# A change to a kernel

A Trainium2 kernel in raw Bass. Each change is traced through the code before it is run; then its result is given, and at the end why.

## The inputs

From the reference program:

~~~python
D_MODEL = 1024
BATCH = 1
SEQ = 512
DEPTH = 2
MLA_HEADS = 4
MLA_Q_RANK = 256
MLA_KV_RANK = 128
MLA_NOPE = 64
MLA_ROPE = 32
MLA_V = 64
MLA_Q_BLOCK = 128
SC_WIDTH = 256
SC_KERNEL = 3
CF_WIDTH = 256
CF_KERNEL = 31
GQ_HEADS = 4
GQ_KV_HEADS = 2
GQ_HEAD_DIM = 64
WINDOW = 128
BLOCK = 128
ROPE_THETA = 10000.0
N_EXPERTS = 16
EXPERT_FF = 1024
EC_CAPACITY_FACTOR = 2
LN_EPS = 1e-5
RMS_EPS = 1e-6
DEEPNORM_ALPHA = (2 * DEPTH) ** 0.25
DEEPNORM_BETA = (8 * DEPTH) ** -0.25
NEG_INF = -1e30
IN_SPLITS = (MLA_Q_RANK, MLA_KV_RANK, MLA_ROPE,
             SC_WIDTH, SC_WIDTH, SC_WIDTH,
             CF_WIDTH, CF_WIDTH,
             GQ_HEADS * GQ_HEAD_DIM, GQ_KV_HEADS * GQ_HEAD_DIM, GQ_KV_HEADS * GQ_HEAD_DIM)
D_IN = sum(IN_SPLITS)
D_MIX = MLA_HEADS * MLA_V + SC_WIDTH + CF_WIDTH + GQ_HEADS * GQ_HEAD_DIM
kernel_name = "hybrid_parallel_mla_conv_swa_ecmoe_encoder"
_drawn_inputs = setup_inputs
def setup_inputs(seed: int = 0) -> dict:
    key = jax.random.key(seed)
    ks = jax.random.split(key, 24)
    L = DEPTH
    x = jax.random.normal(ks[0], (BATCH, SEQ, D_MODEL), jnp.float32)
    offset = jax.random.randint(ks[1], (BATCH, 1), 0, 1024, dtype=jnp.int32)
    positions = (offset + jnp.arange(SEQ, dtype=jnp.int32)[None, :]).astype(jnp.int32)
    return {
        "x": x,
        "positions": positions,
        "w_in": _normal(ks[2], (L, D_MODEL, D_IN), D_MODEL ** -0.5),
        "q_norm_g": 1.0 + _normal(ks[3], (L, MLA_Q_RANK), 0.02),
        "w_uq": _normal(ks[4], (L, MLA_Q_RANK, MLA_HEADS * (MLA_NOPE + MLA_ROPE)), MLA_Q_RANK ** -0.5),
        "kv_norm_g": 1.0 + _normal(ks[5], (L, MLA_KV_RANK), 0.02),
        "w_ukv": _normal(ks[6], (L, MLA_KV_RANK, MLA_HEADS * (MLA_NOPE + MLA_V)), MLA_KV_RANK ** -0.5),
        "sconv_w": _normal(ks[7], (L, SC_KERNEL, SC_WIDTH), SC_KERNEL ** -0.5),
        "cconv_w": _normal(ks[8], (L, CF_KERNEL, CF_WIDTH), CF_KERNEL ** -0.5),
        "cconv_b": _normal(ks[9], (L, CF_WIDTH), 0.02),
        "cnorm_g": 1.0 + _normal(ks[10], (L, CF_WIDTH), 0.02),
        "cnorm_b": _normal(ks[11], (L, CF_WIDTH), 0.02),
        "sink": _normal(ks[12], (L, GQ_HEADS), 0.5),
        "w_out": _normal(ks[13], (L, D_MIX, D_MODEL), DEEPNORM_BETA * D_MIX ** -0.5),
        "ln1_g": 1.0 + _normal(ks[14], (L, D_MODEL), 0.02),
        "ln1_b": _normal(ks[15], (L, D_MODEL), 0.02),
        "w_router": _normal(ks[16], (L, D_MODEL, N_EXPERTS), D_MODEL ** -0.5),
        "b_router": _normal(ks[17], (L, N_EXPERTS), 0.01),
        "w_gate": _normal(ks[18], (L, N_EXPERTS, D_MODEL, EXPERT_FF), D_MODEL ** -0.5),
        "w_up": _normal(ks[19], (L, N_EXPERTS, D_MODEL, EXPERT_FF), D_MODEL ** -0.5),
        "w_down": _normal(ks[20], (L, N_EXPERTS, EXPERT_FF, D_MODEL), DEEPNORM_BETA * EXPERT_FF ** -0.5),
        "ln2_g": 1.0 + _normal(ks[21], (L, D_MODEL), 0.02),
        "ln2_b": _normal(ks[22], (L, D_MODEL), 0.02),
    }
def setup_inputs(seed=0):
    import zlib
    import numpy as np
    out = dict(_drawn_inputs(seed))
    spreads = {}
    factors = {'q_norm_g': 8.0,
     'kv_norm_g': 8.0,
     'cconv_b': 8.0,
     'cnorm_g': 8.0,
     'cnorm_b': 8.0,
     'sink': 29.314,
     'b_router': 8.0}
    for name, (base, spread) in spreads.items():
        noise = np.random.default_rng([zlib.crc32(name.encode()), seed]).standard_normal(out[name].shape)
        drawn = base * np.exp(spread * noise) if base else spread * noise
        out[name] = __import__('jax').numpy.asarray(drawn.astype(out[name].dtype))
    for name, factor in factors.items():
        out[name] = (out[name] * factor).astype(out[name].dtype)
    return out
~~~

## The kernel

This version passes the check below. Parts that the changes do not touch are left out, as marked.

~~~python
from contextlib import ExitStack
import concourse.bass as bass
import numpy as np
from concourse import mybir
F32 = mybir.dt.float32
F32R = mybir.dt.float32r
I32 = mybir.dt.int32
I16 = mybir.dt.int16
U32 = mybir.dt.uint32
ALU = mybir.AluOpType
ACT = mybir.ActivationFunctionType
AX_X = mybir.AxisListType.X
P = 128
DEPTH, D, S = 2, 1024, 512
KD = D // P
NT = S // P
MLA_H, NOPE, ROPE, VD = 4, 64, 32, 64
QK = NOPE + ROPE
# ... lines 19 to 21 left out
N_EXP, FF, CAP = 16, 1024, 64
PAIRS = N_EXP // 2
LN_EPS, RMS_EPS = 1e-5, 1e-6
ALPHA = (2 * DEPTH) ** 0.25
MLA_SCALE = float(QK) ** -0.5
GQ_SCALE = float(GQ_D) ** -0.5
CF_G, CF_A, KV, GQK, QLAT, GQQ, GQV, KROPE, SC_C, SC_H, SC_B = 0, 2, 4, 5, 6, 8, 10, 11, 12, 14, 16
# ... lines 29 to 34 stand in the diff
OUT_HI = (13, 5, 4, 12)
P_SLOT, PT_SLOT, Q_SLOT, K_SLOT = 0, 1, 2, 3
# ... lines 37 to 49 stand in the diff
        place[kind, n] = (slot, count[slot])
    return order, place, count
LOADS, LOADED, LOADS_OF = ring_loads()
FREED = {}
for _name in [*(("w", n) for n in range(IN_SLOTS)), "attention", "mix", "logits",
              *(("chunk", c) for c in range(PAIRS * PAIR_CHUNKS))]:
    FREED[_name] = len(FREED) + 1
N_FREED = len(FREED)
def freed_before(kind, n):
    if kind == "w":
        slot = n
    elif kind == "wout":
        slot = OUT_RAW[n]
    else:
        slot = TURN[n % TURNS]
        if n >= TURNS:
            return 0, FREED["chunk", JOINED * (n - TURNS) + JOINED - 1]
# ... lines 67 to 74 stand in the diff
                  ("q_g", 2), ("kv_g", 1), ("sink", GQ_H), ("b_router", N_EXP)):
    PAR[_name] = _at
    _at += _n
N_PAR = _at
IDENT, ONES, ROT_A, ROT_D, BAND, FREQ = 0, P, 2 * P, 3 * P, 4 * P, 4 * P + 3 * P
N_CONST = FREQ + 1
# ... lines 81 to 86 left out
def bank_uses():
    order = []
    for place, t in enumerate(TILE_ORDER):
        for half in range(2):
            order.append((("xT", t, half), (4 + 2 * place + half) % 8))
# ... lines 92 to 101 left out
    order += [(("SA", i), i % 4) for i in range(NT * MLA_H)]
    order += [(("TA", i), 5 + i % 2) for i in range(NT * MLA_H)]
    order += [(("YA", 0), 7), (("YA", 1), 4)]
    for t in range(NT):
        order += [(("mix", t, n), (2 * t + n) % 4) for n in range(2)]
        order += [(("x1T", t, half), 4 + half) for half in range(2)]
    order += [(("logits",), 6), (("affT",), 7), (("slotT",), 6)]
    for p in range(PAIRS):
        order += [(("xsT", p, half), 6 + half) for half in range(2)]
        order += [(("G", p, n), n) for n in range(2)] + [(("U", p, n), 2 + n) for n in range(2)]
        order += [(("hT", p, half), 6 + half) for half in range(2)]
        order += [(("O", p, n), 4 + n) for n in range(2)]
        order += [(("Y", p, n, t), 6 + t % 2) for n in range(2) for t in range(NT)]
    place, count = {}, [0] * 8
    for name, bank in order:
        place[name] = (bank, count[bank])
        count[bank] += 1
    return place, count
USES, PER_LAYER = bank_uses()
def trunk(nc, x_in, positions, w_in, w_uq, w_ukv, w_router, params, w_out, ln1, ln2, w_moe,
          consts, iota, out):
    x1_rows = nc.dram_tensor("x1_rows", (S, D), F32, kind="Internal").ap()
    with ExitStack() as ctx:
        def sb(name, shape, dt=F32):
            return ctx.enter_context(nc.sbuf_tensor(name, shape, dt))
        def sem(name):
            return ctx.enter_context(nc.semaphore(name))
        with nc.sbuf_tensor("w_lo_first", [P, 4, SLOT], F32R) as w_lo_first, \
                nc.sbuf_tensor("w_lo_middle", [P, 2, SLOT], F32R) as w_lo_middle, \
                nc.sbuf_tensor("w_lo_last", [P, 3, SLOT], F32R) as w_lo_last, \
                nc.sbuf_tensor("wout_lo", [P, X_HI_SLOT - IN_SLOTS, SLOT], F32R) as wout_lo, \
                nc.sbuf_tensor("x_hi", [P, KD, S], F32R) as x_hi, \
                nc.sbuf_tensor("w_hi", [P, 2, SLOT], F32R) as w_hi:
            pass
        ring = sb("ring", [P, RING, SLOT])
        cst = sb("cst", [P, N_CONST])
# ... lines 138 to 145 stand in the diff
                nc.sbuf_tensor("mix_lo", [P, 8, S], F32R) as mix_lo:
            pass
        work = sb("work", [P, 11 * 1024])
        stat = sb("stat", [P, 216])
        cur = sb("cur", [P, 2], I32)
        slot_i = sb("slot_i", [P, PAIRS], I32)
        x_hi_flat = x_hi[:].rearrange("p k s -> p (k s)")
        w_lo = [part[:, n] for part, size in ((w_lo_first, 4), (w_lo_middle, 2), (w_lo_last, 3)) for n in range(size)]
        wout_hi = [w_lo[n] if n < IN_SLOTS else x_hi_flat[:, (n - X_HI_SLOT) * SLOT:(n - X_HI_SLOT + 1) * SLOT]
# ... lines 155 to 157 left out
        ident = cst[:, IDENT:IDENT + P]
        ones = cst[:, ONES:ONES + P]
        rot_a = cst[:, ROT_A:ROT_A + P]
        rot_d = cst[:, ROT_D:ROT_D + P]
        band = cst[:, BAND:BAND + 3 * P]
        freq = cst[:, FREQ:FREQ + 1]
        def view(flat, at, *shape):
            n = int(np.prod(shape))
            v = flat[:, at:at + n]
            if len(shape) == 2:
# ... lines 168 to 173 stand in the diff
        gv = view(Xf, 3584, NT, 2 * GQ_D)
        csq = view(Xf, 0, 2, S)
        crs = view(Xf, 0, S)
        pt_a = view(ring[:, PT_SLOT], 0, 4, S)
        pt_d = view(ring[:, PT_SLOT], 0, GQ_H, 3 * P)
        p_d = view(ring[:, P_SLOT], 0, GQ_H, 3 * P)
        p_a = view(ring[:, P_SLOT], 0, 4, S)
        d_parts = view(ring[:, P_SLOT], 0, 4, S)
        a_parts = view(ring[:, PT_SLOT], 0, 4, S)
        Qh = view(ring[:, Q_SLOT], 0, MLA_H, S)
        Kh = view(ring[:, K_SLOT], 0, MLA_H, S)
        mix = view(work, 4096, 8, S)
        YA, YB, YC, YD = 0, 2, 4, 6
        qlat = view(work, 8192, 2, S)
        V = view(work, 8192, NT, MLA_H * VD)
        kvlat = view(work, 9216, S)
        gq = view(work, 9728, 2, S)
        gk = view(work, 10752, S)
        sq_kv, sq_q, r_kv, r_q = mix[:, YA], (mix[:, YA + 1], mix[:, YD]), mix[:, YD + 1], mix[:, YA]
# ... lines 193 to 209 stand in the diff
        rstd = stat[:, 56:60]
        nmr = stat[:, 60:64]
        mx, nmx, rs, rinv = (stat[:, 64 + 16 * i:80 + 16 * i] for i in range(4))
        snk = stat[:, 128:144]
        halfgb = stat[:, 144:148]
        nsink, snk_arg = stat[:, 180:184], stat[:, 184:200]
        half_neg = stat[:, 148:149]
        lmax, lsum = stat[:, 152:156], stat[:, 156:160]
# ... lines 218 to 226 stand in the diff
        consts_in, iota_in, pos_in = sem("consts_in"), sem("iota_in"), sem("pos_in")
        x_in_tile = [sem(f"x_in{t}") for t in range(NT)]
        params_in, ln1_in, ln2_in = sem("params_in"), sem("ln1_in"), sem("ln2_in")
        x_hi_ready, w_hi_ready, w_lo0_ready, w_lo_ready, w_last_ready = (
            sem(n) for n in ("x_hi_ready", "w_hi_ready", "w_lo0_ready", "w_lo_ready", "w_last_ready"))
        wout_hi_ready, wout_lo_ready, mix_hi_ready, split_hi, split_ready = (
            sem(n) for n in ("wout_hi_ready", "wout_lo_ready", "mix_hi_ready", "split_hi", "split_ready"))
        small_ready = sem("small_ready")
        x_ready, x_stored, x_back = sem("x_ready"), sem("x_stored"), sem("x_back")
        angles_ready, sines_ready, trig_ready = sem("angles_ready"), sem("sines_ready"), sem("trig_ready")
        sconv_ready = sem("sconv_ready")
        cconv_ready, cdev_ready, csq_ready = sem("cconv_ready"), sem("cdev_ready"), sem("csq_ready")
        rnorm_ready, lat_ready, z_ready, th_ready, yc_ready = (
            sem(n) for n in ("rnorm_ready", "lat_ready", "z_ready", "th_ready", "yc_ready"))
        rope_parts, parts_begun = sem("rope_parts"), sem("parts_begun")
        dmax_ready, dexp_done, dp_ready, pvd_done = (
            sem(n) for n in ("dmax_ready", "dexp_done", "dp_ready", "pvd_done"))
        amax_ready, ap_ready, pva_done = sem("amax_ready"), sem("ap_ready"), sem("pva_done")
        var_ready, rstd_ready = sem("var_ready"), sem("rstd_ready")
        x1_ready, x1_stored, y_init = sem("x1_ready"), sem("x1_stored"), sem("y_init")
        nmr_ready, centred, gained, biased = (sem(n) for n in ("nmr_ready", "centred", "gained", "biased"))
        yd_out = sem("yd_out")
# ... lines 249 to 255 stand in the diff
        def at(lay, per_layer, n):
            return lay * per_layer + n
        def bank_count(name, lay, more):
            bank, nth = USES[name]
            return bank, lay * PER_LAYER[bank] + (nth + more)
        def full(eng, name, lay):
            bank, n = bank_count(name, lay, 1)
            eng.wait_ge(bank_full[bank], n)
        def read_out(eng, name, lay):
            bank, n = bank_count(name, lay, 2)
            eng.wait_ge(bank_free[bank], n)
        def before(eng, name, lay):
            bank, n = bank_count(name, lay, 1)
# ... lines 269 to 271 left out
        def fullsem(name):
            return bank_full[USES[name][0]]
        def freesem(name):
            return bank_free[USES[name][0]]
        class Steps:
            def __init__(self, eng, s):
                self.eng, self.sem, self.n = eng, s, 0
            def did(self, ins):
                ins.then_inc(self.sem, 1)
                self.n += 1
            def wait(self):
                self.eng.wait_ge(self.sem, self.n)
            def restart(self):
                self.eng.drain()
                self.eng.sem_clear(self.sem)
                self.n = 0
        block = ctx.enter_context(nc.Block())
        MIX_ORDER = (YC, YC + 1, YB, YB + 1, YD, YD + 1, YA, YA + 1)
        @block.sync
        def _(sp):
            sp.dma_start(cst[:], consts).then_inc(consts_in, 16)
            for t in TILE_ORDER:
                sp.dma_start(X[:, t], x_in[t * P:(t + 1) * P]).then_inc(x_in_tile[t], 16)
            sp.dma_start(slot_iota[:], iota).then_inc(iota_in, 16)
            for lay in range(DEPTH):
                for kind, n in LOADS:
                    slot, _ = LOADED[kind, n]
                    before_lay, count = freed_before(kind, n)
                    if lay + before_lay >= 0:
                        sp.wait_ge(freed, at(lay + before_lay, N_FREED, count))
                    if kind == "w":
                        sp.dma_start(ring[:, slot], w_in[lay, n]).then_inc(slot_full[slot], 16)
                    elif kind == "wout":
                        sp.dma_start(ring[:, slot], w_out[lay, n]).then_inc(slot_full[slot], 16)
# ... lines 306 to 314 stand in the diff
        @block.tensor
        def _(pe):
            mm = nc.tensor.matmul
            def transposed(name, lay, src, n_blocks, retire=0):
                before(pe, name, lay)
                for c in range(n_blocks):
                    ins = nc.tensor.transpose(B(name)[:, c * P:(c + 1) * P], src[:, c * P:(c + 1) * P], ident)
                    if c == 0 and retire:
                        ins.then_inc(freed, retire)
                ins.then_inc(fullsem(name), 1)
# ... lines 325 to 329 left out
            for lay in range(DEPTH):
                for place, t in enumerate(TILE_ORDER):
                    if lay > 0 and place == 0:
# ... lines 333 to 335 left out
                    for half in range(2):
                        if lay > 0 and place > 0:
                            pe.wait_ge(x_ready, at(lay, 6, 2 * place - 1 + (1 if t == 1 else half)))
                        transposed(("xT", t, half), lay, X[:, t, half * 512:half * 512 + 512], 4)
                def w_parts(n):
                    return [a.rearrange("p (c f) -> p c f", c=KD) for a in (w_hi[:, n % 2], w_lo[n])]
                HI_HI, HI_LO, LO_HI = (0, 0), (0, 1), (1, 0)
                def project(i, *passes):
                    n, fc = i // 2, i % 2
                    hi, lo = w_parts(n)
                    for w, x in passes:
                        first, last = (w, x) == HI_HI, (w, x) == LO_HI
                        if i >= 2 and fc == 0 and first:
                            pe.wait_ge(w_hi_ready, at(lay, IN_SLOTS, n + 1))
                        if i >= 2 and fc == 0 and last:
# ... lines 351 to 354 left out
                        if first:
                            before(pe, ("in", i), lay)
                        for k in range(KD):
                            ins = mm(B(("in", i))[:, :], (hi, lo)[w][:, k, fc * P:(fc + 1) * P], (x_hi, x_lo)[x][:, k, :],
                                     start=(first and k == 0), stop=(last and k == KD - 1))
                            if fc == 0 and i > 0 and first and k == 0:
                                ins.then_inc(freed, 1)
                        if last:
                            ins.then_inc(fullsem(("in", i)), 1)
# ... lines 364 to 367 left out
                for t in range(NT):
                    for half in range(2):
                        read_out(pe, ("xT", t, half), lay)
                for i in range(2):
                    project(i, HI_LO)
# ... lines 373 to 378 stand in the diff
                    mm(B(name)[rows, :], ident[rows, rows], cosines, start=True, stop=False)
                    mm(B(name)[rows, :], turn[rows, rows], sines, start=False, stop=True)\
                        .then_inc(fullsem(name), 1)
                def summed(name, parts):
                    before(pe, name, lay)
                    for n, part in enumerate(parts):
                        ins = mm(B(name)[:, :], ones, part, start=(n == 0), stop=(n == len(parts) - 1))
                    ins.then_inc(fullsem(name), 1)
# ... lines 387 to 403 left out
                r = slice(NOPE, QK)
                def window(n):
                    return max(n - 1, 0), min(n + 2, NT)
                def d_scores(n, h):
# ... lines 408 to 411 left out
                    mm(B(("SD", i))[:, 0:(hi - lo) * P], gq[rows, h % 2, n * P:(n + 1) * P],
                       gk[rows, lo * P:hi * P], start=True, stop=True).then_inc(fullsem(("SD", i)), 1)
                def d_turned(n, h, retire=0):
# ... lines 415 to 418 left out
                    for kb in range(hi - lo):
                        ins = nc.tensor.transpose(B(("TD", i))[:, kb * P:(kb + 1) * P],
                                                  p_d[:, h, kb * P:(kb + 1) * P], ident)
                        if kb == 0 and retire:
                            ins.then_inc(freed, retire)
                    ins.then_inc(fullsem(("TD", i)), 1)
                def d_values(n, j):
# ... lines 426 to 436 left out
                    ins.then_inc(pvd_done if j == 0 else fullsem(("YD", n)), 1)
                def q_up(t):
# ... lines 439 to 442 left out
                    ins.then_inc(fullsem(name), 1)
                def k_up(j):
# ... lines 445 to 450 left out
                    ins.then_inc(fullsem(name), 1)
                def v_up(j):
# ... lines 453 to 458 left out
                    ins.then_inc(fullsem(name), 1)
                pe.wait_ge(params_in, at(lay, 64, 64))
# ... lines 461 to 480 left out
                def a_scores(i):
                    h, t = 2 * (i // 8) + i % 2, i // 2 % NT
                    before(pe, ("SA", i), lay)
                    mm(B(("SA", i))[:, :], Qh[0:QK, h, t * P:(t + 1) * P], Kh[0:QK, h, :], start=True, stop=True)\
                        .then_inc(fullsem(("SA", i)), 1)
# ... lines 486 to 517 left out
                def a_values(j, t):
                    if t == 0:
# ... lines 520 to 522 left out
                        before(pe, ("YA", j), lay)
                    for e in range(2):
                        read_out(pe, ("TA", 8 * j + 2 * t + e), lay)
                    for k in range(NT):
                        for e in range(2):
                            h = 2 * j + e
                            ins = mm(B(("YA", j))[64 * e:64 * e + 64, t * P:(t + 1) * P],
                                     V[:, k, h * VD:(h + 1) * VD], pt_a[:, (2 * t + e) % 4, k * P:(k + 1) * P],
                                     start=(k == 0), stop=(k == NT - 1))
                    ins.then_inc(pva_done if t < NT - 1 else fullsem(("YA", j)), 1)
                for i in range(NT * MLA_H):
                    pe.wait_ge(ap_ready, at(lay, NT * MLA_H, i + 1))
# ... lines 535 to 538 left out
                    ins.then_inc(fullsem(("TA", i)), 1)
                    if i + 4 < NT * MLA_H:
# ... lines 541 to 544 left out
                def x1_turned(t):
                    for half in range(2):
                        pe.wait_ge(x1_ready, at(lay, 2 * NT, 2 * t + half + 1))
                        transposed(("x1T", t, half), lay, X[:, t, half * 512:half * 512 + 512], 4)
                def logits(t, retire=0):
                    for k in range(KD):
                        if k % 4 == 0:
                            read_out(pe, ("x1T", t, k // 4), lay)
                        ins = mm(B(("logits",))[:, t * N_EXP:(t + 1) * N_EXP], x1T[:, k, t * P:(t + 1) * P],
                                 wr[:, k, :], start=(k == 0), stop=(k == KD - 1))
                        if k == 0 and retire:
                            ins.then_inc(freed, retire)
                    return ins
                before(pe, ("logits",), lay)
                for t in range(NT):
                    for n in range(2):
                        name = ("mix", t, n)
                        before(pe, name, lay)
                        for number, k in enumerate(MIX_ORDER):
                            if t == 0 and n == 0 and k % 2 == 0:
                                pe.wait_ge(wout_lo_ready, at(lay, 4, number // 2 + 1))
                                if k != YA:
                                    pe.wait_ge(split_ready, at(lay, 6, number + 2))
                                if k == YA:
                                    read_out(pe, ("YA", 0), lay)
                                    read_out(pe, ("YA", 1), lay)
                            rows, cols = slice(t * P, (t + 1) * P), slice(n * 512, (n + 1) * 512)
# ... lines 572 to 578 stand in the diff
                        ins.then_inc(fullsem(name), 1)
                        if t >= 1 and n == 0:
                            x1_turned(t - 1)
                    if t >= 1:
                        logits(t - 1, retire=1 if t == NT - 1 else 0)
                x1_turned(NT - 1)
                logits(NT - 1).then_inc(fullsem(("logits",)), 1)
                full(pe, ("logits",), lay)
                pe.sem_inc(freed, 1)
                pe.wait_ge(aff_ready, at(lay, 1, 1))
                before(pe, ("affT",), lay)
                for t in range(NT):
                    ins = nc.tensor.transpose(B(("affT",))[0:N_EXP, t * P:(t + 1) * P], aff[:, t, :], ident)
                ins.then_inc(fullsem(("affT",)), 1)
# ... lines 593 to 599 left out
                for c, src in enumerate((slotf, vals)):
                    ins = nc.tensor.transpose(B(("slotT",))[:, c * N_EXP:(c + 1) * N_EXP],
                                              src[0:N_EXP].rearrange("p a b -> p (a b)"), ident[0:N_EXP, 0:N_EXP])
                ins.then_inc(fullsem(("slotT",)), 1)
                unread(5)
                def scattered(pair, n, retire=False):
                    if n == 0:
                        pe.wait_ge(g_ready, at(lay, PAIRS, pair + 1))
                    read_out(pe, ("O", pair, n), lay)
                    for t in range(NT):
                        name = ("Y", pair, n, t)
                        before(pe, name, lay)
# ... lines 612 to 627 stand in the diff
                        for n in range(2):
                            before(pe, (kind, pair, n), lay)
                        for k in range(KD):
                            w = chunk(part * KD + k).rearrange("p (e f) -> p e f", e=2)
                            for n in range(2):
                                for e in range(2):
                                    ins = mm(B((kind, pair, n))[64 * e:64 * e + 64, :], xsT[:, k, 64 * e:64 * e + 64],
                                             w[:, e, n * 512:(n + 1) * 512], start=(k == 0), stop=(k == KD - 1))
                                    if n == 0 and e == 0 and part + k > 0:
                                        ins.then_inc(freed, 1)
                                if k == KD - 1:
                                    ins.then_inc(fullsem((kind, pair, n)), 1)
                    for half in range(2):
                        read_out(pe, ("U", pair, half), lay)
                        transposed(("hT", pair, half), lay, hid[:, half * 512:half * 512 + 512], 4,
                                   retire=1 if half == 0 else 0)
                    for half in range(2):
                        read_out(pe, ("hT", pair, half), lay)
                    for n in range(2):
                        before(pe, ("O", pair, n), lay)
                        for q in range(KD // 2):
                            w = chunk(2 * KD + n * (KD // 2) + q).rearrange("p (k e f) -> p k e f", k=2, e=2)
                            for i in range(2):
                                k = 2 * q + i
                                for e in range(2):
                                    ins = mm(B(("O", pair, n))[64 * e:64 * e + 64, :], hidT[:, k, 64 * e:64 * e + 64],
                                             w[:, i, e], start=(k == 0), stop=(k == KD - 1))
                                    if i == 0 and e == 0 and n + q > 0:
                                        ins.then_inc(freed, 1)
                            if (n, q) == (1, 1):
                                scattered(pair, 0)
                        ins.then_inc(fullsem(("O", pair, n)), 1)
                    full(pe, ("O", pair, 1), lay)
                    pe.sem_inc(freed, 1)
                    scattered(pair, 1)
        @block.vector
        def _(v):
            step = Steps(v, dve_step)
            did, wait = step.did, step.wait
            def hold(s, n):
                v.wait_ge(s, n)
                v.sem_inc(passed["dve"], 1)
# ... lines 670 to 722 left out
            for lay in range(DEPTH):
                step.restart()
                for place in (2, 0, 1, 3):
                    t = TILE_ORDER[place]
                    for half in range(2):
                        name = ("xT", t, half)
                        cols = (slice(4 * half, 4 * half + 4), slice(t * P, (t + 1) * P))
                        v.wait_ge(x_hi_ready, at(lay, 2 * NT, 2 * place + half + 1))
# ... lines 731 to 805 left out
                for j in range(2):
                    v.sem_inc(fullsem(("conv", j)), 1)
# ... lines 808 to 862 left out
                def short_conv():
# ... lines 864 to 866 left out
                    for k in range(SC_K):
                        for j in range(2):
                            c = PAR["sconv"] + j * SC_K + k
                            if k == 0:
                                did(nc.vector.tensor_scalar(scc[:, j], prod[:, j, 0:S], par[:, c:c + 1], None,
                                                            ALU.mult))
                            else:
                                v.wait_ge(dve_step, step.n - 1 if (j == 0 or k < SC_K - 1) else step.n)
                                ins = nc.vector.scalar_tensor_tensor(
                                    out=scc[:, j], in0=prod[:, j, k:k + S], scalar=par[:, c:c + 1],
# ... lines 877 to 921 left out
                    did(nc.vector.reciprocal(rinv[:, i:i + 1], rs[:, i:i + 1]))
                    wait()
                    nc.vector.tensor_scalar(p_a[:, i % 4], p_a[:, i % 4], rinv[:, i:i + 1], None, ALU.mult)\
                        .then_inc(ap_ready, 1)
# ... lines 926 to 931 stand in the diff
                d_max(1)
                wout_lower(0)
                d_norm(1)
                gated(0)
# ... lines 936 to 954 left out
                for i in range(NT * MLA_H):
                    if 3 <= i + 2 < NT * MLA_H:
# ... lines 957 to 960 left out
                    if i in (4, 5, 8):
                        mix_lower((4, 5, 8).index(i))
                for j in range(2):
                    mix_low(("YA", j), YA + j, 1 + j)
                hold(x_back, at(lay, 16, 16))
                v.wait_ge(ln1_in, at(lay, 16, 16))
                v.sem_inc(passed["dve"], 1)
                for t in range(NT):
                    for n in range(2):
                        name = ("mix", t, n)
# ... lines 971 to 980 left out
                lg = aff
                full(v, ("logits",), lay)
                v.sem_inc(passed["dve"], 1)
                lgp = B(("logits",))[:, 0:NT * N_EXP].rearrange("p (t e) -> p t e", e=N_EXP)
                br = par[:, PAR["b_router"]:PAR["b_router"] + N_EXP].unsqueeze(1).broadcast_to([P, NT, N_EXP])
                nc.vector.tensor_tensor(lg, lgp, br, ALU.add).then_inc(freesem(("logits",)), 1)
# ... lines 987 to 1000 left out
                nc.vector.tensor_copy(aff2[0:N_EXP, 0], B(("affT",))[0:N_EXP, :]).then_inc(freesem(("affT",)), 1)
# ... lines 1002 to 1032 left out
                for pair in range(PAIRS):
                    last = pair == PAIRS - 1
# ... lines 1035 to 1048 left out
                    for n in range(2):
                        cols = slice(n * 512, (n + 1) * 512)
                        for t in range(NT):
# ... lines 1052 to 1055 left out
                            if last:
# ... lines 1057 to 1059 left out
                                if n == 1:
                                    if t == NT - 1:
                                        v.wait_ge(ln2_in, at(lay, 16, 16))
                                        v.sem_inc(passed["dve"], 1)
                                        layer_norm(lay, 2, ln2_gb, 1, x_ready)
                                    variance(lay, t, 1)
                hold(gained, at(lay, 2, 2))
                nc.vector.tensor_tensor(X[:, 1], X[:, 1], ln2_gb[:, D:2 * D], ALU.add).then_inc(x_ready, 2)
                layer_norm(lay, NT - 1, ln2_gb, 1, x_ready)
        @block.scalar
        def _(ac):
# ... lines 1071 to 1073 left out
            ac.dma_start(trig[:, 5].bitcast(I32), positions.partition_broadcast(P)).then_inc(pos_in, 16)
            nc.scalar.preload_act_table(ACT.Sin)
            ac.wait_ge(small_ready, 1)
            for lay in range(DEPTH):
# ... lines 1078 to 1081 left out
                def w_high(n):
# ... lines 1083 to 1085 left out
                    act(w_hi[:, n % 2], ring[:, n], ACT.Copy).then_inc(w_hi_ready, 1)
                for place, t in enumerate(TILE_ORDER):
                    if place == 2:
                        w_high(0)
                    for half in range(2):
                        name = ("xT", t, half)
                        full(ac, name, lay)
                        act(x_hi[:, 4 * half:4 * half + 4, t * P:(t + 1) * P],
# ... lines 1094 to 1096 left out
                    ac.wait_ge(angles_ready, 1)
                    act(sin_d[:], trig[:, 3], ACT.Sin).then_inc(sines_ready, 1)
                    ac.wait_ge(angles_ready, 2)
                    act(cos_d[:], trig[:, 4], ACT.Sin).then_inc(sines_ready, 1)
                    ac.wait_ge(sines_ready, 2)
# ... lines 1102 to 1109 stand in the diff
                        arrived(name[1])
                    full(ac, name, lay)
                    ins = act(dst, B(name)[:, :] if src is None else src, ACT.Copy, scale=scale)
                    if frees:
                        ins.then_inc(freesem(name), 1)
                    return ins
                for j in range(2):
# ... lines 1117 to 1120 left out
                    act(mix[:, YC + j], B(name)[:, :], ACT.Tanh, scale=0.5).then_inc(freesem(name), 1)
# ... lines 1122 to 1170 left out
                def a_exp(i):
# ... lines 1172 to 1175 left out
                    ac.wait_ge(amax_ready, at(lay, NT * MLA_H, i + 1))
# ... lines 1177 to 1189 left out
                def wout_high(n):
                    j = MIX_ORDER[2 * n] // 2
                    loaded(ac, lay, "wout", j)
                    act(wout_hi[j], ring[:, OUT_RAW[j]], ACT.Copy).then_inc(wout_hi_ready, 1)
# ... lines 1194 to 1216 left out
                for j in range(2):
                    act(csq[:, j], mix[:, YC + j], ACT.Square).then_inc(csq_ready, 1)
# ... lines 1219 to 1222 left out
                def mix_higher(n):
                    for k in MIX_ORDER[2 * n:2 * n + 2]:
                        act(mix_hi[:, k], mix[:, k], ACT.Copy).then_inc(split_hi, 1)
                for n in range(NT):
# ... lines 1227 to 1240 left out
                    if n == 1:
                        for j in range(2):
                            ac.wait_ge(z_ready, at(lay, 2, 2))
                            act(csq[:, j], mix[:, YC + j], ACT.Tanh).then_inc(th_ready, 1)
                full(ac, ("in", N_IN - 1), lay)
                for i in range(NT * MLA_H):
                    if i + 2 < NT * MLA_H:
# ... lines 1248 to 1263 left out
                    if i == 11:
                        mix_high(("YA", 0), YA)
                mix_high(("YA", 1), YA + 1)
                def x1_turned(t):
                    ac.wait_ge(x1_ready, at(lay, 2 * NT, 2 * t + 2))
                    ac.dma_start(x1_rows[t * P:(t + 1) * P], X[:, t]).then_inc(x1_stored, 16)
                    for half in range(2):
                        name = ("x1T", t, half)
                        full(ac, name, lay)
                        act(x1T[:, 4 * half:4 * half + 4, t * P:(t + 1) * P],
                            B(name)[:, :].rearrange("p (c f) -> p c f", c=4), ACT.Copy).then_inc(freesem(name), 1)
                for t in range(NT):
                    x1_turned(t)
                ac.wait_ge(lsub_ready, at(lay, 1, 1))
                act(aff, aff, ACT.Exp).then_inc(lexp_done, 1)
                nc.scalar.preload_act_table(ACT.Silu)
# ... lines 1280 to 1287 stand in the diff
                            full(ac, (kind, pair, half), lay)
                            act(dst[:, 4 * half:4 * half + 4, :].rearrange("p c f -> p (c f)"),
                                B((kind, pair, half))[:, :], ACT.Copy).then_inc(freesem((kind, pair, half)), 1)
                    quarter_copies("xsT", xsT)
                    for n in range(2):
                        full(ac, ("G", pair, n), lay)
                        act(hid[:, n * 512:(n + 1) * 512], B(("G", pair, n))[:, :], ACT.Silu)\
                            .then_inc(freesem(("G", pair, n)), 1)
                    quarter_copies("hT", hidT)
# ... lines 1297 to 1307 left out
        def _(g):
# ... lines 1309 to 1311 left out
            def hold(s, n):
                g.wait_ge(s, n)
                g.sem_inc(passed["pool"], 1)
            for t in TILE_ORDER:
                hold(x_in_tile[t], 16)
                g.dma_start(out[t * P:(t + 1) * P], X[:, t]).then_inc(x_stored, 16)
            g.wait_ge(small_ready, 1)
            def mean_part(lay, t):
                hold(rstd_ready, at(lay, 2 * NT, NT + t + 1))
                nc.gpsimd.tensor_scalar(nmr[:, t:t + 1], mv[:, t, 0:1], rstd[:, t:t + 1], -1.0, ALU.mult, ALU.mult)\
                    .then_inc(nmr_ready, 1)
            def inverse_deviation(lay, t, second):
                hold(var_ready, at(lay, 2 * NT, 4 * second + t + 1))
# ... lines 1325 to 1327 left out
            for lay in range(DEPTH):
                step.restart()
                def w_low(n):
                    hold(w_hi_ready, at(lay, IN_SLOTS, n + 1))
                    tt(w_lo[n], ring[:, n], w_hi[:, n % 2].bitcast(F32), ALU.subtract)\
                        .then_inc(w_lo_ready, 1)
                for n in range(1, IN_SLOTS - 1):
                    w_low(n)
                for t in range(NT):
                    inverse_deviation(lay, t, 0)
                hold(route_ready, at(lay, 1, 1))
                hold(x1_stored, at(lay, 16 * NT, 16 * NT))
# ... lines 1340 to 1351 stand in the diff
                inverse_deviation(lay, 0, 1)
                mean_part(lay, 0)
                hold(centred, at(lay, 2, 1))
                tt(X[:, 0], X[:, 0], ln2_gb[:, 0:D], ALU.mult).then_inc(gained, 1)
                inverse_deviation(lay, 1, 1)
                mean_part(lay, 1)
                inverse_deviation(lay, 2, 1)
                hold(gained, at(lay, 2, 1))
                tt(X[:, 0], X[:, 0], ln2_gb[:, D:2 * D], ALU.add).then_inc(biased, 1)
                hold(centred, at(lay, 2, 2))
                tt(X[:, 1], X[:, 1], ln2_gb[:, 0:D], ALU.mult).then_inc(gained, 1)
                inverse_deviation(lay, 3, 1)
                hold(biased, at(lay, 1, 2))
                for place, t in enumerate(TILE_ORDER):
                    if place > 0:
                        hold(x_ready, at(lay, 6, 6 + 2 * place))
                    g.dma_start(out[t * P:(t + 1) * P], X[:, t]).then_inc(x_stored, 16)
def constants():
    c = np.zeros((P, N_CONST), np.float32)
    c[:, IDENT:IDENT + P] = np.eye(P, dtype=np.float32)
    c[:, ONES:ONES + P] = 1.0
    for at, block in ((ROT_A, ROPE), (ROT_D, GQ_D)):
        half = block // 2
        for m in range(P):
            first = m % block < half
            c[m + half if first else m - half, at + m] = -1.0 if first else 1.0
# ... lines 1378 to 1381 left out
    iota = np.ascontiguousarray(np.broadcast_to(np.arange(S, dtype=np.int16), (P, S)))
    return c, iota
def lay_out(a):
# ... lines 1385 to 1389 left out
    w_in = np.zeros((DEPTH, D, IN_SLOTS * 256), np.float32)
# ... lines 1391 to 1393 left out
    w_in[:, :, KROPE * P + NOPE:KROPE * P + QK] = a["w_in"][:, :, k_rope]
    w_in = w_in.reshape(DEPTH, KD, P, IN_SLOTS, 256).transpose(0, 3, 2, 1, 4).reshape(DEPTH, IN_SLOTS, P, SLOT)
    ukv = a["w_ukv"].reshape(DEPTH, KV_RANK, MLA_H, 2, 64).transpose(0, 1, 3, 2, 4).reshape(DEPTH, KV_RANK, -1)
    uq = a["w_uq"].reshape(DEPTH, Q_RANK, MLA_H, QK)
    uq = np.concatenate([uq[..., :NOPE].reshape(DEPTH, Q_RANK, -1), uq[..., NOPE:].reshape(DEPTH, Q_RANK, -1)], axis=2)
    w_out = a["w_out"].reshape(DEPTH, D // P // 2, 2, P, D).transpose(0, 1, 3, 2, 4).reshape(DEPTH, -1, P, SLOT)
    def by_rows(w):
        return w.reshape(DEPTH, PAIRS, 2, KD, P, FF).transpose(0, 1, 3, 4, 2, 5).reshape(DEPTH, PAIRS, KD, P, SLOT)
    def by_halves(w):
        w = w.reshape(DEPTH, PAIRS, 2, KD // 2, 2, P, 2, D // 2).transpose(0, 1, 6, 3, 5, 4, 2, 7)
        return w.reshape(DEPTH, PAIRS, KD, P, SLOT)
    w_moe = np.concatenate([by_rows(a["w_gate"]), by_rows(a["w_up"]), by_halves(a["w_down"])], axis=2)
# ... lines 1406 to 1433 left out
~~~

## The check

Each version is built for the chip and then run in the instruction-level simulator with its race detector on. The run must end, and the outputs must be finite and agree with the reference within bounds. A version can fail by a data race, a semaphore race, a deadlock, NaN or inf, wrong values, a read of memory that it has not written, or a refusal by the build. The simulator fills memory that was never written with NaN and refuses most reads of bytes that still belong to an earlier tile.

## Change 1, to the kernel above

~~~diff
--- before.py
+++ after.py
@@ -29,6 +29,7 @@
 N_IN = 18
 IN_SLOTS = N_IN // 2
 RING = 16
+N_SLOTS = 20
 SLOT = 2 * FF
 X_HI_SLOT, W_HI_SLOT = 12, 14
 OUT_RAW = (8, 9, 10, 11)
@@ -37,13 +38,14 @@
 PAIR_CHUNKS = 3 * KD
 JOINED = 2
 PIECES = PAIRS * PAIR_CHUNKS // JOINED
-TURN = (6, 14, 0, 4, 8, 10, 12, 2)
+TURN = (6, 14, 0, 10, 12, 16, 18, 8, 4, 2)
 TURNS = len(TURN)
+LN2_SLOT = 18
 def ring_loads():
     order = [("w", n) for n in range(IN_SLOTS)] + [("wout", j) for j in (2, 1, 3)]
     order += [("piece", 0), ("wout", 0), ("piece", 1), ("piece", 2)]
     order += [("piece", m) for m in range(3, PIECES)]
-    place, count = {}, [0] * RING
+    place, count = {}, [0] * N_SLOTS
     for kind, n in order:
         slot = {"w": n, "wout": OUT_RAW[n % 4], "piece": TURN[n % TURNS]}[kind]
         count[slot] += 1
@@ -67,8 +69,11 @@
         return 0, FREED[{6: ("w", 7), 14: ("w", 8), 0: "attention", 2: "logits"}.get(slot, "mix")]
     if (kind, n) == ("wout", 0):
         return 0, FREED["w", 8]
-    last = PIECES - TURNS + TURN.index(slot - slot % 2)
-    return -1, FREED["chunk", JOINED * last + JOINED - 1]
+    return -1, last_freed(slot)
+def last_freed(slot):
+    turn = TURN.index(slot - slot % 2)
+    last = turn + (PIECES - 1 - turn) // TURNS * TURNS
+    return FREED["chunk", JOINED * last + JOINED - 1]
 PAR = {}
 _at = 0
 for _name, _n in (("sconv", 2 * SC_K), ("cconv", 2 * CF_K), ("cconv_b", 2), ("cnorm_g", 2), ("cnorm_b", 2),
@@ -138,8 +143,7 @@
         slot_iota = sb("slot_iota", [P, S], I16)
         cos_a, sin_a, cos_d, sin_d = (sb(n, [P, S]) for n in ("cos_a", "sin_a", "cos_d", "sin_d"))
         par = sb("par", [P, N_PAR])
-        wq = sb("wq", [P, 2, MLA_H * QK])
-        wkv = sb("wkv", [P, MLA_H * (NOPE + VD)])
+        w_up = sb("w_up", [P, 2 * MLA_H * QK + MLA_H * (NOPE + VD)])
         wr = sb("wr", [P, KD, N_EXP])
         X = sb("X", [P, NT, D])
         with nc.sbuf_tensor("x_lo", [P, KD, S], F32R) as x_lo, \
@@ -168,6 +172,12 @@
                 v = v.rearrange("p (a b) -> p a b", b=shape[1])
             return v
         Xf = X[:].rearrange("p t f -> p (t f)")
+        wq = view(w_up, 0, 2, MLA_H * QK)
+        wkv = view(w_up, 2 * MLA_H * QK, MLA_H * (NOPE + VD))
+        def slots(first, n):
+            if first < RING:
+                return ring[:, first:first + n].rearrange("p a f -> p (a f)")
+            return work[:, (first - RING) * SLOT:(first - RING + n) * SLOT]
         u = view(Xf, 0, 2, S + CF_K - 1)
         scc = view(Xf, 1084, 2, S)
         prod = view(Xf, 2108, 2, S + SC_K - 1)
@@ -193,17 +203,17 @@
         gv_turned = mix[:, YA + 1]
         ln1_gb = view(work, 8192, 2 * D)
         x1T = ring[:, Q_SLOT:Q_SLOT + 2].rearrange("p a f -> p (a f)").rearrange("p (k s) -> p k s", k=KD)
-        xs = view(work, 4096, 2, D)
-        xsT = view(work, 6144, KD, P)
-        hid = view(work, 7168, FF)
-        hidT = view(work, 8192, KD, P)
+        xs = view(work, 8192, D)
+        xsT = view(work, 9216, KD, P)
         o_sb = view(work, 9216, D)
-        G = view(work, 10240, S)
+        hid = view(work, 10240, FF)
+        hidT = view(w_up, 0, KD, P)
+        G = cst[:, ONES:ONES + S]
         aff2 = view(work, 10240, 2, S)
-        ln2_gb = view(work, 0, 2 * D)
-        vals = view(work, 7168, 2, CAP)
-        slotf = view(work, 7168 + 128, 2, CAP)
-        idx = view(work, 7168 + 256, CAP).bitcast(U32)
+        ln2_gb = slots(LN2_SLOT, 1)
+        vals = view(work, 9216, 2, CAP)
+        slotf = view(work, 9216 + 128, 2, CAP)
+        idx = view(work, 9216 + 256, CAP).bitcast(U32)
         trig = view(work, 4096, 6, S)
         bn = stat[:, 0:48].rearrange("p (t k) -> p t k", k=12)
         mv = stat[:, 48:56].rearrange("p (t k) -> p t k", k=2)
@@ -218,9 +228,9 @@
         slot_f = stat[:, 160:168]
         slot_gate = stat[:, 168:176]
         c_rms, c_ln = stat[:, 176:177], stat[:, 177:178]
-        aff = view(work, 7168 + 384, NT, N_EXP)
+        aff = view(work, 9216 + 384, NT, N_EXP)
         banks = [ctx.enter_context(nc.psum_tensor(f"bank{i}", [P, 512], F32)) for i in range(8)]
-        slot_full = [sem(f"slot_full{i}") for i in range(RING)]
+        slot_full = [sem(f"slot_full{i}") for i in range(N_SLOTS)]
         freed = sem("freed")
         bank_full = [sem(f"bank_full{i}") for i in range(8)]
         bank_free = [sem(f"bank_free{i}") for i in range(8)]
@@ -249,7 +259,7 @@
         lsub_ready, lexp_done, aff_ready, slots_ready, route_ready = (
             sem(n) for n in ("lsub_ready", "lexp_done", "aff_ready", "slots_ready", "route_ready"))
         cur_ready = sem("cur_ready")
-        xs_full = [sem(f"xs_full{i}") for i in range(2)]
+        xs_full, consts_back = sem("xs_full"), sem("consts_back")
         g_ready = sem("g_ready")
         dve_step, act_step, pool_step = sem("dve_step"), sem("act_step"), sem("pool_step")
         passed = {e: sem(f"passed_{e}") for e in ("dve", "act", "pool", "pe")}
@@ -306,9 +316,11 @@
                     else:
                         if n == 2:
                             sp.dma_start(ln1_gb, ln1[lay].partition_broadcast(P)).then_inc(ln1_in, 16)
-                        sp.dma_start(ring[:, slot:slot + JOINED].rearrange("p a f -> p (a f)"),
+                        sp.dma_start(slots(slot, JOINED),
                                      w_moe[lay, JOINED * n // PAIR_CHUNKS, n % (PAIR_CHUNKS // JOINED)])\
                             .then_inc(slot_full[slot], 16)
+                sp.wait_ge(freed, at(lay, N_FREED, last_freed(LN2_SLOT)))
+                sp.dma_start(ln2_gb, ln2[lay].partition_broadcast(P)).then_inc(ln2_in, 16)
         def loaded(eng, lay, kind, n):
             slot, nth = LOADED[kind, n]
             eng.wait_ge(slot_full[slot], 16 * (lay * LOADS_OF[slot] + nth))
@@ -373,6 +385,8 @@
                 pe.wait_ge(w_lo0_ready, at(lay, 1, 1))
                 for i in range(2):
                     project(i, LO_HI)
+                if lay > 0:
+                    pe.wait_ge(consts_back, 16 * lay)
                 def roped(name, ready, turn, cosines, sines, rows=slice(0, P)):
                     pe.wait_ge(rope_parts, at(lay, 5, ready))
                     before(pe, name, lay)
@@ -572,7 +586,7 @@
                             hi, lo = (a[k // 2].rearrange("p (c f) -> p c f", c=2)[:, k % 2, cols]
                                       for a in (wout_hi, wout_low))
                             ins = mm(B(name)[:, :], mix_hi[:, k, rows], hi, start=(number == 0), stop=False)
-                            if t == 0 and n == 0 and number == 0:
+                            if t == 0 and n == 0 and k == YA:
                                 ins.then_inc(freed, 1)
                             mm(B(name)[:, :], mix_hi[:, k, rows], lo, start=False, stop=False)
                             ins = mm(B(name)[:, :], mix_lo[:, k, rows], hi, start=False, stop=(number == 7))
@@ -612,16 +626,15 @@
                         mm(B(name)[:, :], G[:, t * P:(t + 1) * P], o_sb[:, n * 512:(n + 1) * 512],
                            start=True, stop=True).then_inc(fullsem(name), 1)
                 for pair in range(PAIRS):
-                    b = pair % 2
                     def chunk(c):
                         c += pair * PAIR_CHUNKS
                         m, part = divmod(c, JOINED)
                         if part == 0:
                             loaded(pe, lay, "piece", m)
-                        return ring[:, TURN[m % TURNS] + part]
-                    pe.wait_ge(xs_full[b], at(lay, 16 * PAIRS // 2, 16 * (pair // 2 + 1)))
+                        return slots(TURN[m % TURNS] + part, 1)
+                    pe.wait_ge(xs_full, at(lay, 16 * PAIRS, 16 * (pair + 1)))
                     for half in range(2):
-                        transposed(("xsT", pair, half), lay, xs[:, b, half * 512:half * 512 + 512], 4)
+                        transposed(("xsT", pair, half), lay, xs[:, half * 512:half * 512 + 512], 4)
                     for half in range(2):
                         read_out(pe, ("xsT", pair, half), lay)
                     for part, kind in enumerate("GU"):
@@ -926,6 +939,8 @@
                 r = slice(NOPE, QK)
                 turned_parts(("in", KROPE), 4, cos_a, sin_a, 1.0, (a_parts[r, 0], a_parts[r, 1]), r)
                 turned_parts(("qup", 2), 5, cos_a, sin_a, MLA_SCALE, (a_parts[:, 2], a_parts[:, 3]))
+                if lay > 0:
+                    hold(consts_back, 16 * lay)
                 d_max(0)
                 cf_centred()
                 d_norm(0)
@@ -1102,8 +1117,10 @@
                 nc.scalar.preload_act_table_set("exp_and_others")
                 ac.wait_ge(x_stored, at(lay, 16 * NT, 16 * NT))
                 ac.dma_start(par[:], params[lay]).then_inc(params_in, 16)
-                ac.dma_start(wq[:], w_uq[lay].rearrange("(c p) f -> p c f", p=P)).then_inc(params_in, 16)
-                ac.dma_start(wkv[:], w_ukv[lay]).then_inc(params_in, 16)
+                ac.dma_start(wq, w_uq[lay].rearrange("(c p) f -> p c f", p=P)).then_inc(params_in, 16)
+                ac.dma_start(wkv, w_ukv[lay]).then_inc(params_in, 16)
+                if lay > 0:
+                    ac.dma_start(cst[:, ONES:ONES + S], consts[:, ONES:ONES + S]).then_inc(consts_back, 16)
                 ac.dma_start(wr[:], w_router[lay].rearrange("(c p) f -> p c f", p=P)).then_inc(params_in, 16)
                 def copy_out(name, dst, src=None, scale=1.0, frees=True):
                     if name[0] == "in":
@@ -1280,8 +1297,6 @@
                 ac.wait_ge(x1_stored, at(lay, 16 * NT, 16 * NT))
                 for t in range(NT):
                     act(X[:, t], X[:, t], ACT.Copy, scale=ALPHA).then_inc(y_init, 1)
-                ac.wait_ge(xs_full[0], at(lay, 16 * PAIRS // 2, 16))
-                ac.dma_start(ln2_gb, ln2[lay].partition_broadcast(P)).then_inc(ln2_in, 16)
                 for pair in range(PAIRS):
                     def quarter_copies(kind, dst):
                         for half in range(2):
@@ -1340,12 +1355,12 @@
                 def gather(b, pair, count):
                     nc.gpsimd.tensor_copy(cur[:, b:b + 1], slot_i[:, pair:pair + 1]).then_inc(cur_ready, 1)
                     hold(cur_ready, count)
-                    nc.gpsimd.indirect_dma_start(xs[:, b, :], None, x1_rows,
+                    nc.gpsimd.indirect_dma_start(xs, None, x1_rows,
                                                  bass.IndirectOffsetOnAxis(ap=cur[:, b:b + 1], axis=0))\
-                        .then_inc(xs_full[b], 16)
+                        .then_inc(xs_full, 16)
                 for pair in range(PAIRS):
-                    if pair >= 2:
-                        hold(fullsem(("xsT", pair - 2, 1)), bank_count(("xsT", pair - 2, 1), lay, 1)[1])
+                    if pair >= 1:
+                        hold(fullsem(("xsT", pair - 1, 1)), bank_count(("xsT", pair - 1, 1), lay, 1)[1])
                     gather(pair % 2, pair, at(lay, PAIRS, pair + 1))
                 g.wait_ge(ln2_in, at(lay, 16, 16))
                 g.sem_inc(passed["pool"], 1)
~~~

### Trace

1. The hunks in order.
- Constants: `N_SLOTS = 20`; `TURN` grows from 8 to 10 entries; `LN2_SLOT = 18`; counts are sized by `N_SLOTS`.
- `last_freed` replaces the formula for the last piece in a slot.
- `wq` and `wkv` become views of one `w_up`; `slots()` maps slots 16..19 onto `work`.
- `xs`, `xsT`, `hid`, `hidT`, `G`, `ln2_gb`, `vals`, `slotf`, `idx`, `aff` move; `xs` loses its second buffer.
- Semaphores: 20 `slot_full`, one `xs_full`, new `consts_back`.
- SP: pieces go to `slots(slot, JOINED)`; the ln2 load moves here from ACT.
- PE: wait on `consts_back`, `freed` increment moved to `k == YA`, single `xs_full`.
- DVE: hold on `consts_back`. ACT: `cst` columns reloaded when `lay > 0`. Pool: gather held on pair - 1.

2. Slot addresses. SLOT is 2048. `slots(16, 2)` is work 0..4095 and `slots(18, 2)` is work 4096..8191. `slots(19, 1)` is 6144..8191. The printed MoE views now sit at 8192 and above: `xs` 8192..9215, `xsT` and `o_sb` 9216..10239, `hid` 10240..11263, the end of `work` (11264). None meets slots 16..19 except `ln2_gb`, 4096..6143.

3. `last_freed`, by hand, with PIECES = 96. Slot 6: turn 0, last 90. Slot 14: 91. Slot 0: 92. Slot 10: 93. Slot 12: 94. Slot 16: 95. Slot 18: turn 6, 6 + 89//10*10 = 86. Slot 8: 87. Slot 4: 88. Slot 2: turn 9, 89. These are the last ten pieces, one per slot. Odd slots go through `slot - slot % 2`. Loads per layer are 10 for slot 16 and 9 for slot 18, and `LOADS_OF` comes from the same count.

4. Does the `freed` numbering survive? FREED gives w 1..9, attention 10, mix 11, logits 12, chunk c at 13 + c. The increment on the first mix matmul served attention; `logits(t - 1, retire=1 if t == NT - 1 else 0)` serves mix; `pe.sem_inc(freed, 1)` serves logits. The new condition `t == 0 and n == 0 and k == YA` holds once, at number 6. It is still one increment between the same neighbours, only later.

5. Could that delay close a cycle? The matmul at number 6 waits for `wout_lo_ready` 4, `split_ready` and the YA copies. Those need wout 0..3. The load order puts wout 2, 1, 3, piece 0, wout 0 and piece 1 ahead of piece 2, the first to wait for attention. `ln1_gb` is loaded there too and is needed only by x1. No cycle.

6. First pieces: 3 (slot 10), 4 (12), 5 (16), 6 (18), 7 (8), 8 (4) all wait for mix; 9 (slot 2) waits for logits; 10 (slot 6) waits for chunk 1. Do 5 and 6 overwrite `mix_hi` or `mix_lo`? The mix increment sits on the first matmul of `logits(2)`, issued after t = 3, n = 1. The Trainium skill's TensorE page says MATMULs start and complete in program order, so every mix matmul has read its operands. The definition of `mix_hi` is left out, but its printed PE reads all come before that increment. Slots 12, 13, 4 and 5 hold wout highs and 8..11 lows, under the same increment.

7. Layer 1 over slots 16 and 18. `x_lo` lies in work 0..4095 if the nested allocation is contiguous. DVE writes it only after `x_hi_ready`, which follows xT transposes that PE issues after all of layer 0's chunks, piece 95 included.

8. `ln2_gb`. SP waits `at(lay, N_FREED, last_freed(18))` = chunk 173, value 186. Chunk 173 is number 5 of the last pair, whose gate matmuls free it without needing ln2. Piece 95 waits only for chunk 2*85+1 = 171, so SP reaches this wait. DVE waits for `ln2_in` at pair 7, n = 1, t = 3, later. In layer 1, ACT writes `mix` after `x_stored` 128; DVE's own writes follow transposes of all finished X tiles. Pool's reads of `ln2_gb` come before `gained` and `biased`, on which those tiles depend. No overlap remains.

9. `xsT` and `o_sb` share bytes. Pair p: G and U read `xsT`; O matmuls come after them on PE; ACT writes `o_sb` from a full O bank. `scattered(pair, 1)` then reads `o_sb` before PE issues the xsT transposes of p + 1, and ACT copies only when those banks are full. Both directions are ordered through PE.

10. Single `xs`. Gather for pair 1 holds on `fullsem(("xsT", 0, 1))`, bank 7; pair 7 holds on pair 6. Half 1 completes after half 0, so both reads of `xs` are done. PE has already passed `xs_full` 16*(p) before that transpose, so could the 16 engine increments of two gathers mix? Gather p + 1 starts only after PE's wait for p, so none can. Layer 1 begins at 128 + 16. `cur[:, b]` is rewritten two pairs on, after an even stronger hold. Pair 0 is behind `route_ready` and `x1_stored`.

11. `aff`, `vals`, `slotf`, `idx` now lie at 9216..9663, under the bias half of `ln1_gb`. `lg` is written after the logits bank is full, which needs all x1T copies and hence all `x1_ready`; ln1 is finished by then. Next `xsT` for pair 0: its bank 6 use follows slotT in that bank, and gather needs `route_ready`. `hid` over `aff2` is behind the same chain. The routing lines are partly left out; the printed transposes of `slotf` and `vals` precede pair 0 on PE.

12. `hidT` is 1024 floats inside `w_up` (768 + 512 = 1280), the same total as before. `wq` and `wkv` belong to attention, complete by then. Layer 1's loads follow `x_stored` 128, which needs every Y and so every O matmul. `params_in` still receives four DMAs, 64 per layer.

13. `G` is cst 128..639: ones, rot_a, rot_d and the first 128 columns of band. `ident` (0..127) and `freq` (896) survive. Who reads the damaged part in layer 1? ACT reloads exactly `consts[:, ONES:ONES + S]` after `x_stored` 128, hence after the last scatter matmul. PE waits for 16 before `roped` and `summed`; only transposes with `ident` and projections 0 and 1 are printed earlier. DVE holds before `d_max(0)`. In layer 0 neither waits and `consts_in` supplied the values. Left-out DVE and PE lines before these waits cannot be checked; no printed one names band or ones.

14. New waits and operands. ACT issues the reload before any work that PE's wait could block, so no deadlock. ACT's removed wait on `xs_full[0]` protected only the ln2 load it preceded. All moved operands are F32 in SBUF, within 128 partitions. Four more `slot_full` semaphores plus one, less one, is small growth.

15. Weighing. No fault was met. The riskiest access is `G` over the constants, closed by the reload with `pe.wait_ge(consts_back, 16 * lay)` and DVE's hold. Next are the pieces over `mix`, closed by the retire in `logits(2)`. The remaining risk is in left-out readers of `ones`, `band` or the routing views. The forecast is a pass.

Verdict before the run: it passes the check (chance of passing: 84 in 100).

### Result

The version passed the check.

## Why change 1 passed

A near version failed with a data race:

~~~text
RaceCondition: Single-core race (core 0)
WRITE(work) without proper synchronization with prior op READ(mix_lo) which is PE instruction #763, but this WRITE is only synchronized with PE instructions through #758. The current op is SDMA packets on HWDGE queue of SP (qSPDynamicHW) engines 0,1,2,3,4,5,6,7,8,9,10,11,12,13,14,15 (#22 on engine 0).
Prior Instruction I-1507 :  PE Matmult out=[dt.float32@bank0_set:[[512, 128], [1, 512]]] in=[dt.float32r@x_hi_set+3072:[[4096, 128], [1, 512]], dt.float32r@mix_lo_set+512:[[4096, 128], [1, 128]]] start_tensor_calc=False stop_tensor_calc=True tile_size=(128, 128) tile_position=(0, 0)  update:S[bank_full0]++1
[cut]
~~~

From that version to this one:

~~~diff
--- before.py
+++ after.py
@@ -39,5 +39,5 @@
 JOINED = 2
 PIECES = PAIRS * PAIR_CHUNKS // JOINED
-TURN = (6, 14, 18, 0, 10, 12, 16, 8, 4, 2)
+TURN = (6, 14, 0, 10, 12, 16, 18, 8, 4, 2)
 TURNS = len(TURN)
 LN2_SLOT = 18
@@ -67,5 +67,5 @@
         if n >= TURNS:
             return 0, FREED["chunk", JOINED * (n - TURNS) + JOINED - 1]
-        return 0, FREED[{6: ("w", 7), 14: ("w", 8), 18: "attention", 0: "attention", 2: "logits"}.get(slot, "mix")]
+        return 0, FREED[{6: ("w", 7), 14: ("w", 8), 0: "attention", 2: "logits"}.get(slot, "mix")]
     if (kind, n) == ("wout", 0):
         return 0, FREED["w", 8]
~~~

The riskiest placement is expert pieces in slots 16 and 18, which `slots()` maps onto `work` 0 to 8191. Slot 18 is 4096 to 8191, where the near run's message finds `mix_lo`. Here piece 6 goes there, and `freed_before` makes it wait for "mix". That count is raised on the first matmul of `logits(2)`, issued after the last mix matmul; the Trainium skill's TensorE page says MATMULs complete in program order, so every read of `mix_lo` has ended.

The near version put 18 third in `TURN`, so piece 2 landed there after only "attention", raised by the matmul under `k == YA`. The message names the pair: a DMA on SP's queue writing `work`, against PE #763 reading `mix_lo_set+512` into bank 0 with stop true. That is k = YA + 1, the last matmul of tile 0, n = 0. The write is synchronized only through #758. Counting three matmuls per k, #758 is the first of k = YA, which fits the increment. Five matmuls later `mix_lo` was still being read.

The deciding rule comes from the code and the message: a load over operand bytes needs a count raised after their last reader. "attention" frees slot 0 but not `work` 4096 to 8191. This version keeps 0 on "attention" and lets 18 fall to the default "mix".

On a chip. No chip run of this version is shown, and a pass in the simulator leaves that open.

The trace in hindsight. The forecast was right. Step 6 decided it: pieces 5 and 6 wait for "mix", and the increment follows every mix matmul; it left the address of `mix_lo` open, which the near message settles. Step 10 is loose in "PE has already passed `xs_full` 16*(p)": that is the count before gather p, whose hold is on pair p - 1; before gather p + 1, PE has passed 16 * (p + 1), and the conclusion stands. Step 5 is wrong to list `split_ready` among the waits at number 6: `if k != YA` skips it there, and PE met its last `split_ready` wait at number 4, so the conclusion stands. Step 14 is wrong that all moved operands are F32: `idx` is bitcast to U32, as it was before the change. Steps 3 and 8 recount correctly: 86 for slot 18, chunk 173, value 186. Steps 6, 11, 13 and 15 noted left-out lines; step 7 assumed the allocation of `x_lo`. The pass settles, for the simulator, the doubts about left-out readers of `ones`, `band` and the routing views.

To carry over. When a load is moved into memory that other operands occupied, check that the count it waits for is raised after the last instruction that reads those bytes, not merely after the phase that freed some other slot.
